# A change to a kernel

A Trainium2 kernel in Tile for eight cores. Each change is traced through the code before it is run; then its result is given, and at the end why.

## The inputs

From the reference program:

~~~python
D_MODEL = 2048
BATCH = 1
SEQ = 512
DEPTH = 1
D_MIX = D_MODEL
SSD_WIDTH = D_MIX // 2
ATT_WIDTH = D_MIX - SSD_WIDTH
SSD_HEAD_DIM = 64
SSD_HEADS = SSD_WIDTH // SSD_HEAD_DIM
SSD_GROUPS = 2
SSD_STATE = 128
SSD_CHUNK = 128
CONV_WIDTH = 4
CONV_CH = SSD_WIDTH + 2 * SSD_GROUPS * SSD_STATE
ATT_HEAD_DIM = 64
ATT_HEADS = ATT_WIDTH // ATT_HEAD_DIM
ATT_KV_HEADS = 4
ATT_GROUP = ATT_HEADS // ATT_KV_HEADS
KV_WIDTH = ATT_KV_HEADS * ATT_HEAD_DIM
CMP_BLOCK = 32
CMP_STRIDE = 16
CMP_HIDDEN = 256
SEL_BLOCK = 64
N_SELECT = 16
WINDOW = 512
Q_BLOCK = 128
N_BRANCH = 3
ROPE_THETA = 500000.0
ROPE_DIM = ATT_HEAD_DIM // 4
D_FF = -((-8 * D_MODEL) // (3 * 256)) * 256
NORM_EPS = 1e-6
NEG_INF = -1e30
FORCE_SCORE = 1e4
IN_WIDTHS = (SSD_WIDTH, CONV_CH, SSD_HEADS, ATT_WIDTH, KV_WIDTH, KV_WIDTH, KV_WIDTH, KV_WIDTH, KV_WIDTH, KV_WIDTH, ATT_HEADS * N_BRANCH)
D_IN = sum(IN_WIDTHS)
kernel_name = 'hymba_ssd_nsa_hybrid_block'
_drawn_inputs = setup_float32
def setup_float32(seed: int = 0) -> dict:
    key = jax.random.key(0)
    k = jax.random.split(key, 24)
    f32 = jnp.float32
    L = DEPTH
    def dense(kk, shape, fan_in):
        return jax.random.normal(kk, shape, f32) * fan_in ** -0.5
    def gain(kk, shape):
        return 1.0 + 0.05 * jax.random.normal(kk, shape, f32)
    dt = jnp.exp(jax.random.uniform(k[5], (L, SSD_HEADS), f32, math.log(1e-3), math.log(1e-1)))
    return {
        'x': jax.random.normal(k[0], (BATCH, SEQ, D_MODEL), f32),
        'attn_norm_w': gain(k[1], (L, D_MODEL)),
        'w_in': dense(k[2], (L, D_MODEL, D_IN), D_MODEL),
        'conv_w': dense(k[3], (L, CONV_WIDTH, CONV_CH), CONV_WIDTH),
        'conv_b': 0.01 * jax.random.normal(k[4], (L, CONV_CH), f32),
        'dt_bias': dt + jnp.log(-jnp.expm1(-dt)),
        'a_log': jnp.log(jax.random.uniform(k[6], (L, SSD_HEADS), f32, 1.0, 16.0)),
        'd_skip': 1.0 + 0.1 * jax.random.normal(k[7], (L, SSD_HEADS), f32),
        'ssd_norm_w': gain(k[8], (L, SSD_WIDTH)),
        'cmp_w1_k': dense(k[9], (L, CMP_BLOCK * ATT_HEAD_DIM, CMP_HIDDEN), CMP_BLOCK * ATT_HEAD_DIM),
        'cmp_w2_k': dense(k[10], (L, CMP_HIDDEN, ATT_HEAD_DIM), CMP_HIDDEN),
        'cmp_w1_v': dense(k[11], (L, CMP_BLOCK * ATT_HEAD_DIM, CMP_HIDDEN), CMP_BLOCK * ATT_HEAD_DIM),
        'cmp_w2_v': dense(k[12], (L, CMP_HIDDEN, ATT_HEAD_DIM), CMP_HIDDEN),
        'cmp_pe_k': 0.1 * jax.random.normal(k[13], (L, CMP_BLOCK, ATT_HEAD_DIM), f32),
        'cmp_pe_v': 0.1 * jax.random.normal(k[14], (L, CMP_BLOCK, ATT_HEAD_DIM), f32),
        'w_out': dense(k[15], (L, D_MIX, D_MODEL), D_MIX),
        'ffn_norm_w': gain(k[16], (L, D_MODEL)),
        'w_gate': dense(k[17], (L, D_MODEL, D_FF), D_MODEL),
        'w_up': dense(k[18], (L, D_MODEL, D_FF), D_MODEL),
        'w_down': dense(k[19], (L, D_FF, D_MODEL), D_FF),
        'final_norm_w': gain(k[20], (D_MODEL,)),
    }
def setup_float32(seed=0):
    import zlib
    import numpy as np
    out = dict(_drawn_inputs(seed))
    spreads = {}
    factors = {'conv_b': 6.661, 'cmp_pe_k': 33.153, 'cmp_pe_v': 3.48}
    for name, (base, spread) in spreads.items():
        noise = np.random.default_rng([zlib.crc32(name.encode()), seed]).standard_normal(out[name].shape)
        drawn = base * np.exp(spread * noise) if base else spread * noise
        out[name] = jnp.asarray(drawn.astype(out[name].dtype))
    for name, factor in factors.items():
        out[name] = (out[name] * factor).astype(out[name].dtype)
    return out
def setup_inputs():
    return {k: jnp.asarray(v).astype(jnp.bfloat16) for k, v in setup_float32(0).items()}
~~~

## The kernel

This version passes the check below. Parts that the changes do not touch are left out, as marked.

~~~python
import numpy as np
import ml_dtypes
from concourse import mybir
import concourse.bass as bass
BF = mybir.dt.bfloat16
F32 = mybir.dt.float32
ACT = mybir.ActivationFunctionType
ALU = mybir.AluOpType
AX = mybir.AxisListType
ALL = [list(range(8))]
EIGHT = ("core_a", "core_b", "hbm")
NEG = -float(2.0 ** 99)
EPS = 1e-6
EXPSET = "exp_and_others"
def input_shard_spec():
    return {
        "w_gate": (None, None, EIGHT),
        "w_up": (None, None, EIGHT),
        "w_down": (None, EIGHT, None),
        "w_out": (None, None, EIGHT),
        "dt_bias": (None, EIGHT),
        "a_log": (None, EIGHT),
        "ssd_norm_w": (None, EIGHT),
        "ffn_norm_w": (None, EIGHT),
        "final_norm_w": (EIGHT,),
    }
# ... lines 27 to 63 left out
def kernel(tc, ins, outs):
    nc = tc.nc
    V, S, G, T, SP = nc.vector, nc.scalar, nc.gpsimd, nc.tensor, nc.sync
    E = mybir.EngineType
# ... lines 68 to 74 left out
    with tc.sbuf_pool(name="ar", bufs=1) as arp, tc.sbuf_pool(name="sb", bufs=1) as sb, \
# ... lines 76 to 80 left out
        def big(shape, name):
            return pmm.tile(shape, F32, name=name, tag="mm")
        def att(shape, name):
            return pat.tile(shape, F32, name=name, tag="at")
        smb = psm.tile([128, 2, 512], BF, name="smb")
        turn = [0]
        def med(shape, dt, name):
            s_ = smb[:, turn[0]]
            turn[0] ^= 1
            n = int(np.prod(shape[1:]))
            s_ = s_[:, 0:n] if dt == BF else s_.bitcast(F32)[:, 0:n]
            if len(shape) == 3:
                return s_.rearrange("p (a b) -> p a b", a=shape[1])
            if len(shape) == 4:
                return s_.rearrange("p (a b c) -> p a b c", a=shape[1], b=shape[2])
            return s_
        xcb = pxc.tile([128, 512], F32, name="xcb")
        XOFF = {"stp": 0, "rbp": 0, "vec": 256, "hid": 320, "cpk": 384, "cpv": 384, "acp": 448, "ysq": 456, "hsp": 460, "fsp": 464}
        def xch(shape, dt, name):
            o_ = XOFF[name[:3]]
            n = int(np.prod(shape[1:]))
            s_ = xcb[:, o_:o_ + n] if dt == F32 else xcb[:, o_:o_ + n // 2].bitcast(BF)
            if len(shape) == 3:
                return s_.rearrange("p (a b) -> p a b", a=shape[1])
            if len(shape) == 4:
                return s_.rearrange("p (a b c) -> p a b c", a=shape[1], b=shape[2])
            return s_
        def run(gen):
            for _ in gen:
                pass
        def weave(*gens):
            live = list(gens)
            while live:
                for x_ in list(live):
                    if next(x_, "end") == "end":
                        live.remove(x_)
        def seq(*gens):
            for x_ in gens:
                yield from x_
        def gate(tile, dep):
            V.tensor_copy(tile, dep)
        def collect(dsts, srcs, pats, key):
            with tc.collective(replica_groups=ALL, shared_outs=list(dsts), sems=len(dsts)) as cc:
                ns = [cc.remote_dma_broadcast_einops(d, s_, remote_sem=sm_, **{key: p_}) for d, s_, p_, sm_ in zip(dsts, srcs, pats, cc.sems)]
                for d, n, sm_ in zip(dsts, ns, cc.sems):
                    cc.wait_inc(sm_, n, acquire=[d])
        def ag(dst, src):
            collect([dst], [src], ["R p f -> S p R f"], "repeat")
        S.preload_act_table_set(EXPSET)
        idt = sb.tile([128, 128], BF, name="idt")
        rowsa = sb.tile([128, 128], BF, name="rowsa")
        V.memset(rowsa[:], 0.0)
        xq = arp.tile([128, 1024], BF, name="xq", offset=82208)
# ... lines 134 to 136 left out
        cf = sb.tile([128, cf_np.shape[1]], F32, name="cf")
        wv = ins["w_in"][0].rearrange("(k p) c -> p k c", p=128)
        wt = {}
        WOFF = {"ksw": (16416, 128), "q": (20512, 128), "bc": (24608, 128), "X": (28704, 128), "dg": (32800, 8), "v": (33056, 128), "kcvc": (37152, 128), "z": (41248, 128)}
        for nm, (o_, w_) in WOFF.items():
            wt[nm] = arp.tile([128, 16, w_], BF, name="w_" + nm, offset=o_)
        def wload(nm, parts):
            c = 0
            for st, n in parts:
                SP.dma_start(out=wt[nm][:, :, c:c + n], in_=wv[:, :, bass.ds(st, n)])
                c += n
                if nm != "ksw":
                    small()
# ... lines 150 to 156 left out
        upad = {}
        for nm in "BCX":
            u = arp.tile([128, 515], BF, name="u" + nm, offset=125216 + 3072 + 1056 * "BCX".index(nm))
            V.memset(u[:, 0:3], 0.0)
            upad[nm] = u
        vpad = sb.tile([128, 4, 2, 2, 128], BF, name="vpad")
        vcmp = sb.tile([128, 2, 128], BF, name="vcmp")
        kcmp = sb.tile([128, 2, 31], BF, name="kcmp")
        kpad = sb.tile([128, 2, 2, 512], BF, name="kpad")
        pcz_ = [sb.tile([128, 2, 2, 128], BF, name=f"pcz{i}") for i in range(2)]
        prevp = sb.tile([128, 4, 2, 128], BF, name="prevp")
        xdtp = sb.tile([128, 2, 2, 2, 128], BF, name="xdtp")
        hidk = sb.tile([128, 2, 31], BF, name="hidk")
        hidv = sb.tile([128, 2, 128], BF, name="hidv")
        kcvc = sb.tile([128, 512], BF, name="kcvc")
        ksw = sb.tile([128, 512], BF, name="ksw")
        hO = sb.tile([128, 2, 512], F32, name="hO")
        aT5 = sb.tile([128, 256], BF, name="aT5")
        rows = sb.tile([128, 128], BF, name="rows")
        rows1 = sb.tile([128, 128], BF, name="rows1")
# ... lines 177 to 180 left out
        payA = arp.tile([128, 4, 128], BF, name="payA", offset=84256)
        payB = arp.tile([128, 257], F32, name="payB", offset=85280)
        payBb = payB[:].bitcast(BF)
        junk = arp.tile([128, 1024], BF, name="junk", offset=80160)
# ... lines 185 to 191 left out
        anwf = sb.tile([128, 8], F32, name="anwf")
        V.tensor_copy(anwf[:], p[:, 0:8])
        S.activation(junk[:], xq[:], ACT.Square, accum_out=payB[:, 256:257])
        V.tensor_tensor(out=payA[:], in0=xtp[0], in1=anwf[:, 0:4].unsqueeze(2).broadcast_to([128, 4, 128]), op=ALU.mult)
        V.tensor_tensor(out=payBb[:, 0:512].rearrange("p (k t) -> p k t", k=4), in0=xtp[1], in1=anwf[:, 4:8].unsqueeze(2).broadcast_to([128, 4, 128]), op=ALU.mult)
        xa = arp.tile([128, 8, 512], BF, name="xa", offset=0)
        xb = arp.tile([128, 8, 257], F32, name="xb", offset=8192)
        collect([xa[:], xb[:]], [payA[:].rearrange("p k t -> p (k t)"), payB[:]], ["R p f -> S p R f"] * 2, "repeat")
        xav = xa[:].rearrange("p (t c) f -> p c t f", c=2)
        xbv = xb[:].bitcast(BF).rearrange("p (t c) f -> p c t f", c=2)
        def xTv(c, kk, ts):
            if kk < 4:
                return xav[:, c, ts, kk * 128:kk * 128 + 128]
            return xbv[:, c, ts, (kk - 4) * 128:(kk - 4) * 128 + 128]
        KO = [(c, kk) for kk in range(8) for c in range(2)]
# ... lines 207 to 210 left out
        for nm, src, n in (("cwBC", cwv[:, 1024:1536].rearrange("w (s g c) -> w s g c", s=2, g=2)[:, :, bass.ds(g, 1), :].rearrange("w s o c -> w s (o c)"), 8),
                           ("cbBC", cbv[0, 1024:1536].rearrange("(s g c) -> s g c", s=2, g=2)[:, bass.ds(g, 1), :].rearrange("s o c -> s (o c)"), 2),
                           ("cwX", cwv[:, bass.ds(pid * 128, 128)], 4), ("cbX", cbv[:, bass.ds(pid * 128, 128)], 1),
                           ("pek", ins["cmp_pe_k"][0].rearrange("(t q) d -> t (q d)", q=2), 16), ("pev", ins["cmp_pe_v"][0].rearrange("(t q) d -> t (q d)", q=2), 16),
                           ("snw", ins["ssd_norm_w"][:, :], 1),
                           ("fnw", ins["ffn_norm_w"][0].rearrange("(k p) -> k p", p=128), 2),
# ... lines 217 to 222 left out
        def small(n=1):
            for _ in range(n):
                if smalls:
                    o_, i_ = smalls.pop(0)
                    SP.dma_start(out=o_, in_=i_)
        ubc = sb.tile([128, 256], BF, name="ubc")
        landBC = arp.tile([128, 8, 256], BF, name="landBC", offset=45344)
        cb = sb.tile([128, cb_np.shape[1]], BF, name="cb")
        def C(n, rows=128):
            o, w = off[n]
            return cb[0:rows, o:o + w]
        ones = C("ones")
        dtal = sb.tile([128, 4], BF, name="dtal")
        dskip = sb.tile([128, 1], BF, name="dskip")
        w1 = {}
        w2 = sb.tile([128, 2, 192], BF, name="w2")
        xo = sb.tile([128, 4, 256], BF, name="xo")
        for i, s_ in enumerate("kv"):
            w1[s_] = arp.tile([128, 16, 256], BF, name="w1" + s_, offset=55584 + 8192 * i)
        wo = arp.tile([128, 16, 256], BF, name="wo", offset=71968)
# ... lines 243 to 267 left out
        GOFF = {("g", 0): (80160, 256), ("u", 0): (88352, 256), ("g", 256): (96544, 384), ("u", 256): (108832, 384)}
        def load_gu(lo, dep):
            for n in "gu":
                o_, w_ = GOFF[n, lo]
                t = wgu[n, lo] = arp.tile([128, 16, w_], BF, name=f"w{n}{lo}", offset=o_)
                if n == "g":
                    gate(t[0:1, 0, 0:1], dep)
                for kk in range(2):
                    SP.dma_start(out=t[:, 8 * kk:8 * kk + 8], in_=ins["w_gate" if n == "g" else "w_up"][0].rearrange("(k p) c -> p k c", p=128)[:, 8 * kk:8 * kk + 8, lo:lo + w_])
        def load_gu5():
            wgu[5] = arp.tile([128, 16, 128], BF, name="wgu5", offset=121120)
            for i, n in enumerate(("w_gate", "w_up")):
                SP.dma_start(out=wgu[5][:, :, 64 * i:64 * i + 64], in_=ins[n][0].rearrange("(k p) c -> p k c", p=128)[:, :, 640:704])
        def rsqrt(dst, src, n, w):
            tmp = sb.tile([128, w], F32, name="rs_tmp", tag="rs_tmp", bufs=2)
            V.tensor_scalar(out=tmp[:], in0=src, scalar1=1.0 / n, scalar2=EPS, op0=ALU.mult, op1=ALU.add)
            G.tensor_tensor(out=dst, in0=tmp[:], in1=mhalf[:, 0:w], op=ALU.pow)
        def rbcast(r, nt, nm):
            p = big([128, 512], "rbp" + nm)
            for t in range(nt):
                T.matmul(p[:, t * 128:t * 128 + 128], lhsT=r[:, t:t + 1].broadcast_to([128, 128]), rhs=identf, start=True, stop=True)
            b = sb.tile([128, nt * 128], F32, name="rb" + nm)
            V.tensor_copy(b[:], p[:, 0:nt * 128])
            return b
        def silu(dst, xh, shape, P=128):
            t = sb.tile(shape, BF, name="th", tag=f"th{shape[1]}", bufs=2)
            S.activation(t[0:P], xh, ACT.Tanh)
            V.scalar_tensor_tensor(out=dst, in0=t[0:P], scalar=1.0, in1=xh, op0=ALU.add, op1=ALU.mult)
        def proj(nm, p, ts):
            for i, (c, kk) in enumerate(KO):
                T.matmul(p, lhsT=wt[nm][:, c * 8 + kk, :], rhs=xTv(c, kk, ts), start=i == 0, stop=i == 15)
                if i % 4 == 3:
                    yield
        def flat(p):
            return p[:].rearrange("p t f -> p (t f)")
        ALLT = slice(0, 4)
        H = [dict(), dict()]
        D0 = {}
        pk = big([128, 4, 128], "pj_ksw")
        run(proj("ksw", pk[:], ALLT))
        sst = sb.tile([128, 4], F32, name="sst")
        xs = xb[:].rearrange("p (t c) f -> p t c f", c=2)
        V.tensor_tensor(out=sst[:], in0=xs[:, :, 0, 256], in1=xs[:, :, 1, 256], op=ALU.add)
        rt = sb.tile([128, 4], F32, name="rt")
        rsqrt(rt[:], sst[:], 2048, 4)
        rb = rbcast(rt, 4, "x")
        V.tensor_tensor(out=ksw[:], in0=flat(pk), in1=rb[:], op=ALU.mult)
        q = sb.tile([128, 512], BF, name="q")
        qr = sb.tile([128, 512], BF, name="qr")
        pq_ = big([128, 4, 128], "pj_q")
        run(proj("q", pq_[:], ALLT))
        V.tensor_tensor(out=q[:], in0=flat(pq_), in1=rb[:], op=ALU.mult)
        pb_ = big([128, 2, 128], "pj_bc")
        run(proj("bc", pb_[:], bass.ds((pt_ % 2) * 2, 2)))
        V.tensor_tensor(out=ubc[:], in0=flat(pb_), in1=rb[:, bass.ds((pv % 2) * 256, 256)], op=ALU.mult)
# ... lines 323 to 326 left out
        vec1 = sb.tile([128, 16], F32, name="vec1")
# ... lines 328 to 330 left out
        hcb = sb.tile([128, 3], F32, name="hcb")
        V.tensor_scalar(out=hcb[:, 0:2], in0=vec1[:, 8:10], scalar1=0.5, scalar2=None, op0=ALU.mult)
        V.tensor_scalar(out=hcb[:, 2:3], in0=vec1[:, 14:15], scalar1=0.5, scalar2=None, op0=ALU.mult)
        dgs = {}
        for nm in "BCX":
            dg = arp.tile([128, 4, 128], BF, name="dg" + nm, offset=125216 + 1024 * "BCX".index(nm))
# ... lines 337 to 342 left out
        V_ = {}
        def vcol(nm):
            return V_["vec"][:, ro[nm][0]:ro[nm][0] + ro[nm][1]]
        def g_vec():
            vecp = xch([128, 128], BF, "vecp")
            T.transpose(vecp, rows[:], ident)
            V_["vec"] = sb.tile([128, 64], F32, name="vec")
            V.tensor_copy(V_["vec"][:], vecp[:, 0:64])
            yield
        tok = sb.tile([128, 4, 8], F32, name="tok")
        def g_dg():
            p = att([128, 4, 8], "dgp")
            for t in range(4):
                for i, (c, kk) in enumerate(KO):
                    T.matmul(p[:, t, :], lhsT=xTv(c, kk, t), rhs=wt["dg"][:, c * 8 + kk, :], start=i == 0, stop=i == 15)
            V.tensor_tensor(out=tok[:], in0=p[:], in1=rt[:].unsqueeze(2).broadcast_to([128, 4, 8]), op=ALU.mult)
            yield
        def g_v():
            for hf in range(2):
                p = att([128, 2, 128], f"vp{hf}")
                for t in range(2):
                    for i, (c, kk) in enumerate(KO):
                        T.matmul(p[:, t, :], lhsT=xTv(c, kk, 2 * hf + t), rhs=wt["v"][:, c * 8 + kk, :], start=i == 0, stop=i == 15)
                        if i % 8 == 7:
                            yield
                ts = slice(2 * hf, 2 * hf + 2)
                for b in range(2):
                    V.tensor_tensor(out=vpad[:, ts, b, 0, 0:64], in0=p[:, :, 64 * b:64 + 64 * b], in1=rt[:, ts].unsqueeze(2).broadcast_to([128, 2, 64]), op=ALU.mult)
                G.tensor_copy(vpad[:, ts, :, 1, 64:128], vpad[:, ts, :, 0, 0:64])
            yield
        def g_X():
            p = big([128, 4, 128], "pj_X")
            yield from proj("X", p[:], ALLT)
            V.tensor_tensor(out=upad["X"][:, 3:515], in0=flat(p), in1=rb[:], op=ALU.mult)
            yield
        def g_z():
            p = big([128, 4, 128], "pj_z")
            yield from proj("z", p[:], ALLT)
            zh = sb.tile([128, 512], BF, name="zh", tag="xh", bufs=2)
            V.scalar_tensor_tensor(out=zh[:], in0=flat(p), scalar=0.5, in1=rb[:], op0=ALU.mult, op1=ALU.mult)
            yield
            zs = sb.tile([128, 512], BF, name="zs")
            silu(zs[:], zh[:], [128, 512])
            D0["zs"] = zs
        def g_conv(nm):
            if nm != "X":
                V.tensor_copy(upad[nm][:, 3:515].rearrange("p (a b) -> p a b", a=2), landBC[:, bass.ds((pv // 4) * 4 + (2 if nm == "C" else 0), 2), :])
            p = big([128, 512], f"cv{nm}")
            for w in range(4):
                T.matmul(p[:], lhsT=dgs[nm][:, w, :], rhs=upad[nm][:, w:w + 512], start=w == 0, stop=w == 3)
            yield
            hb = hcb[:, "BCX".index(nm):"BCX".index(nm) + 1]
            th = sb.tile([128, 512], BF, name="th", tag="th512", bufs=2)
            S.activation(th[:], p[:], ACT.Tanh, scale=0.5, bias=hb)
            xh = sb.tile([128, 512], BF, name="xh", tag="xh", bufs=2)
            V.tensor_scalar(out=xh[:], in0=p[:], scalar1=0.5, scalar2=hb, op0=ALU.mult, op1=ALU.add)
            yield
            c = sb.tile([128, 512], BF, name=f"c{nm}")
            V.scalar_tensor_tensor(out=c[:], in0=th[:], scalar=1.0, in1=xh[:], op0=ALU.add, op1=ALU.mult)
            D0["c" + nm] = c
            yield
        dt = sb.tile([128, 4, 2], F32, name="dt")
        adt = sb.tile([128, 4, 2], F32, name="adt")
        gates = sb.tile([128, 4, 6], F32, name="gates")
        dskf = sb.tile([128, 1], F32, name="dskf")
        dtf = sb.tile([128, 4], F32, name="dtf")
        aex = sb.tile([128, 2], F32, name="aex")
        def dtg():
            V.tensor_copy(dtf[:], dtal[:])
            dtx = sb.tile([128, 4, 2], F32, name="dtx")
            V.tensor_tensor(out=dtx[:], in0=tok[:, :, 0:2], in1=dtf[:, 0:2].unsqueeze(1).broadcast_to([128, 4, 2]), op=ALU.add)
            dab = sb.tile([128, 4, 2], F32, name="dab")
            V.scalar_tensor_tensor(out=dab[:], in0=dtx[:], scalar=-1.0, in1=dtx[:], op0=ALU.mult, op1=ALU.max)
            S.activation(gates[:], tok[:, :, 2:8], ACT.Tanh, scale=0.5)
            S.activation(aex[:], dtf[:, 2:4], ACT.Exp)
            S.activation(dab[:], dab[:], ACT.Exp, scale=-1.0)
            S.activation(dab[:], dab[:], ACT.Ln, bias=1.0)
            S.preload_act_table_set(EXPSET)
            V.tensor_scalar(out=gates[:], in0=gates[:], scalar1=1.0, scalar2=0.5, op0=ALU.add, op1=ALU.mult)
            V.scalar_tensor_tensor(out=dt[:], in0=dtx[:], scalar=0.0, in1=dab[:], op0=ALU.max, op1=ALU.add)
            V.scalar_tensor_tensor(out=adt[:], in0=dt[:], scalar=-1.0, in1=aex[:].unsqueeze(1).broadcast_to([128, 4, 2]), op0=ALU.mult, op1=ALU.mult)
        st_prev = [None]
        def g_ssd(hf):
            c0 = 256 * hf
            BT, CT, XT = (D0["c" + n][:, c0:c0 + 256] for n in "BCX")
# ... lines 428 to 435 left out
            nega = sb.tile([128, 2, 2], F32, name=f"nega{hf}")
            V.tensor_scalar(out=nega[:], in0=acp[:], scalar1=-1.0, scalar2=None, op0=ALU.mult)
            ea = sb.tile([128, 2, 256], BF, name=f"ea{hf}", tag="s1k", bufs=5)
            S.activation(ea[:], ap[:].rearrange("p h c l -> p h (c l)"), ACT.Exp)
            decs = sb.tile([128, 2, 2], F32, name=f"decs{hf}")
            cdec = sb.tile([128, 2, 2], F32, name=f"cdec{hf}")
# ... lines 442 to 444 left out
            p = pmm.tile([128, 2, 2, 128], BF, name=f"bxt{hf}", tag="mm")
# ... lines 446 to 454 left out
            btok = sb.tile([128, 2, 128], BF, name=f"btok{hf}", tag="btok")
            S.copy(btok[:], p[:, 0])
            xd_ = xdtp[:, hf]
            xdec = sb.tile([128, 2, 2, 64], BF, name=f"xdec{hf}", tag="xdec")
# ... lines 459 to 461 left out
            de = sb.tile([128, 2, 2, 128], BF, name=f"de{hf}", tag="s1k", bufs=5)
# ... lines 463 to 468 left out
            for c in range(2):
                sl = slice(c * 128, c * 128 + 128)
                T.matmul(cbp[:, sl], lhsT=BT[:, sl], rhs=CT[:, sl], start=True, stop=True)
            yield
            mt = sb.tile([128, 2, 256], BF, name=f"mt{hf}", tag="s1k", bufs=5)
            cx = sb.tile([128, 2, 256], BF, name=f"cx{hf}", tag="s1k", bufs=5)
            V.tensor_tensor(out=cx[:], in0=CT.unsqueeze(1).broadcast_to([128, 2, 256]), in1=ea[:], op=ALU.mult)
            nst = 2 if hf == 0 else 1
            stp = xch([128, 2, 2, 64], F32, f"stp{hf}")
            for c in range(nst):
                T.matmul(stp[:, c], lhsT=btok[:, c, :], rhs=xdec[:, c], start=True, stop=True)
            yield
            V.tensor_tensor(out=mt[:], in0=cbp[:].unsqueeze(1).broadcast_to([128, 2, 256]), in1=de[:].rearrange("p h c l -> p h (c l)"), op=ALU.mult)
            for c in range(nst):
                ci = 2 * hf + c
                st = sb.tile([128, 2, 64], F32, name=f"st{ci}")
                if ci == 0:
                    V.tensor_copy(st[:], stp[:, 0])
                else:
                    for h in range(2):
                        V.scalar_tensor_tensor(out=st[:, h, :], in0=st_prev[0][:, h, :], scalar=cdec[:, c, h:h + 1], in1=stp[:, c, h, :], op0=ALU.mult, op1=ALU.add)
                for h in range(2):
                    V.tensor_copy(prevp[:, ci + 1, h, 64 * h:64 * h + 64], st[:, h])
                st_prev[0] = st
            yield
            yp = att([128, 256], f"yp{hf}")
            for c in range(2):
                ci = 2 * hf + c
                sl = slice(c * 128, c * 128 + 128)
                for h in range(2):
# ... lines 499 to 505 left out
            ysk = sb.tile([128, 256], F32, name=f"ysk{hf}", tag="ysk")
            V.scalar_tensor_tensor(out=ysk[:], in0=XT, scalar=dskf[:, 0:1], in1=yp[:], op0=ALU.mult, op1=ALU.add)
            H[hf]["ysk"] = ysk
        def g_pay(hf):
            c0 = 256 * hf
            ysk = H[hf]["ysk"]
            payt = sb.tile([128, 258], F32, name=f"pay{hf}", tag="pay", bufs=2)
            H[hf]["payt"] = payt
            yz = sb.tile([128, 256], F32, name=f"yz{hf}", tag="s1k", bufs=5)
            V.tensor_tensor(out=yz[:], in0=ysk[:], in1=D0["zs"][:, c0:c0 + 256], op=ALU.mult)
            S.activation(payt[:].bitcast(BF)[:, 0:256], yz[:], ACT.Copy, scale=vcol("snw"))
            sq = sb.tile([128, 256], BF, name=f"sq{hf}", tag="sq")
            S.activation(sq[:], yz[:], ACT.Square)
            yield
            p = xch([128, 2], F32, f"ysq{hf}")
            for t in range(2):
                T.matmul(p[:, t:t + 1], lhsT=sq[:, t * 128:t * 128 + 128], rhs=ones[:, 0:1], start=True, stop=True)
            V.tensor_copy(payt[:, 256:258], p)
            yield
        def rope(keep, p, dsts):
            a = sb.tile([128, 512], BF, name="ra", tag="ra")
            b = sb.tile([128, 512], BF, name="rbb", tag="rbb")
            V.tensor_tensor(out=b[:], in0=keep[:], in1=C("cos"), op=ALU.mult)
            V.tensor_tensor(out=a[:], in0=p[:], in1=C("sin"), op=ALU.mult)
            for lo, hi, dst in dsts:
                V.tensor_tensor(out=dst, in0=a[lo:hi], in1=b[lo:hi], op=ALU.add)
        def g_qrope():
            p = att([128, 512], "rpq")
            T.matmul(p[:], lhsT=C("swap"), rhs=q[:], start=True, stop=True)
            yield
            rope(q, p, [(0, 128, qr[:])])
            yield
        def g_krope():
            p = att([128, 512], "rpk")
            T.matmul(p[:], lhsT=C("swap"), rhs=ksw[:], start=True, stop=True)
            yield
            rope(ksw, p, [(0, 64, kpad[0:64, 0, 0, :]), (64, 128, kpad[64:128, 1, 1, :])])
            S.copy(kpad[64:128, 1, 0, :], kpad[0:64, 0, 0, :])
            S.copy(kpad[0:64, 0, 1, :], kpad[64:128, 1, 1, :])
            yield
        def g_kcvc():
            p = big([128, 4, 128], "pj_kcvc")
            yield from proj("kcvc", p[:], ALLT)
            V.tensor_tensor(out=kcvc[:], in0=flat(p), in1=rb[:], op=ALU.mult)
            yield
        kps = {}
        def g_kp():
            for i, s_ in enumerate("kv"):
                kp = kps[s_] = sb.tile([128, 16, 32], BF, name=f"kp{s_}")
                b = 64 * i
                for par in range(2):
                    for h_ in range(2):
                        src = kcvc[b:b + 64, 16 * h_:16 * h_ + 496].rearrange("p (i t q) -> p q t i", t=8, q=2)[:, par]
                        (V.tensor_copy if par else S.copy)(kp[64 * par:64 * par + 64, 8 * h_:8 * h_ + 8, 0:31], src)
                V.tensor_copy(kp[:, :, 31], vcol("pe" + s_))
            yield
        def g_hid(s_):
            p = xch([128, 2, 32], F32, f"hidp{s_}")
            for m in range(2):
                for t in range(16):
                    T.matmul(p[:, m, :], lhsT=w1[s_][:, t, m * 128:m * 128 + 128], rhs=kps[s_][:, t, :], start=t == 0, stop=t == 15)
                yield
            pb = sb.tile([128, 2], F32, name=f"pb{s_}")
            V.tensor_copy(pb[:], p[:, :, 31])
            hh = sb.tile([128, 2, 31], BF, name=f"hh{s_}", tag="hh", bufs=2)
            for m in range(2):
                V.tensor_scalar(out=hh[:, m, :], in0=p[:, m, 0:31], scalar1=pb[:, m:m + 1], scalar2=0.5, op0=ALU.add, op1=ALU.mult)
            th = sb.tile([128, 2, 31], BF, name=f"hth{s_}", tag="hth", bufs=2)
            S.activation(th[:], hh[:], ACT.Tanh)
            yield
            V.scalar_tensor_tensor(out=(hidk if s_ == "k" else hidv)[:, :, 0:31], in0=th[:], scalar=1.0, in1=hh[:], op0=ALU.add, op1=ALU.mult)
            p = xch([128, 64], F32, f"cp{s_}")
            for m in range(2):
                if s_ == "k":
                    T.matmul(p[:, 0:31], lhsT=w2[:, m, 0:128], rhs=hidk[:, m, :], start=m == 0, stop=m == 1)
                else:
                    T.matmul(p[:], lhsT=hidv[:, m, :], rhs=w2[:, m, 128:192], start=m == 0, stop=m == 1)
            yield
            for h in range(2):
                if s_ == "k":
                    V.tensor_copy(kcmp[64 * h:64 * h + 64, h, :], p[64 * h:64 * h + 64, 0:31])
                else:
                    V.tensor_copy(vcmp[:, h, 64 * h:64 * h + 64], p[:])
            yield
        def at_score(hf, h, b, qi):
            c0 = 256 * hf
            mx = sb.tile([128, 2], F32, name="mx", tag="mx", bufs=6)
            nm = sb.tile([128, 2], F32, name="nm", tag="nm", bufs=6)
            sm = sb.tile([128, 2], F32, name="sm", tag="sm", bufs=6)
            if b == 0:
                nk = 15 if hf == 0 else 31
                ps_ = att([128, 2, 32], f"sc{hf}{h}")
                for a in range(2):
                    p = ps_[:, a, 0:nk]
                    T.matmul(p, lhsT=q[:, c0 + a * 128:c0 + a * 128 + 128], rhs=kcmp[:, h, 0:nk], start=True, stop=False)
                    c_ = (2 * hf + a) * 32
                    T.matmul(p, lhsT=ident, rhs=C("cmq")[:, c_:c_ + nk], start=False, stop=True)
                V.reduce_max(mx[:], ps_[:, :, 0:nk], axis=AX.X)
                V.tensor_scalar(out=nm[:], in0=mx[:], scalar1=-0.125, scalar2=None, op0=ALU.mult)
                for a in range(2):
                    S.activation(pcz_[hf][:, h, a, 0:nk], ps_[:, a, 0:nk], ACT.Exp, scale=0.125, bias=nm[:, a:a + 1], accum_out=sm[:, a:a + 1])
                P = (None, nk)
            else:
                n = (2 * hf + qi + 1) * 128
                p = att([128, n], f"s{hf}{h}{b}{qi}")
                T.matmul(p[:], lhsT=qr[:, c0 + qi * 128:c0 + qi * 128 + 128], rhs=kpad[:, h, b - 1, 0:n], start=True, stop=False)
                T.matmul(p[:, n - 128:n], lhsT=ident, rhs=C("mqk"), start=False, stop=True)
                V.reduce_max(mx[:, 0:1], p[:], axis=AX.X)
                V.tensor_scalar(out=nm[:, 0:1], in0=mx[:, 0:1], scalar1=-0.125, scalar2=None, op0=ALU.mult)
                P = sb.tile([128, 512], BF, name="pq", tag="pq", bufs=5)
                S.activation(P[:, 0:n], p[:], ACT.Exp, scale=0.125, bias=nm[:, 0:1], accum_out=sm[:, 0:1])
            H[hf][h, b, qi] = (P, sm)
        def at_scale(hf, h, b, qi):
            P, sm = H[hf][h, b, qi]
            co = sb.tile([128, 2], F32, name="co", tag="co", bufs=6)
            if b == 0:
# ... lines 622 to 625 left out
                nk = P[1]
                V.tensor_tensor(out=pcz_[hf][:, h, :, 0:nk], in0=pcz_[hf][:, h, :, 0:nk], in1=co[:].unsqueeze(2).broadcast_to([128, 2, nk]), op=ALU.mult)
            else:
                n = (2 * hf + qi + 1) * 128
                V.reciprocal(co[:, 0:1], sm[:, 0:1])
                V.tensor_scalar(out=P[:, 0:n], in0=P[:, 0:n], scalar1=co[:, 0:1], scalar2=gates[:, 2 * hf + qi, 3 * h + b:3 * h + b + 1], op0=ALU.mult, op1=ALU.mult)
        def at_trans(hf, h, b, qi):
            P, sm = H[hf][h, b, qi]
            nb = 2 if b == 0 else 2 * hf + qi + 1
            tp = med([128, nb, 128], BF, f"tp{hf}{h}{b}{qi}")
            for a in range(nb):
                T.transpose(tp[:, a, :], pcz_[hf][:, h, a, :] if b == 0 else P[:, a * 128:a * 128 + 128], ident)
            pT = sb.tile([128, 4, 128], BF, name="pT", tag="pT", bufs=4)
            S.copy(pT[:, 0:nb], tp)
            H[hf][h, b, qi] = (pT, nb)
        def at_value(hf, h, b, qi, first, last):
            if first:
                D0["oT"] = big([128, 2, 256], "oT")
            oT = D0["oT"][:, hf]
            pT, nb = H[hf][h, b, qi]
            for ki in range(nb):
                if b == 0:
                    T.matmul(oT[:, ki * 128:ki * 128 + 128], lhsT=vcmp[:, h, :], rhs=pT[:, ki, :], start=False, stop=last and ki == nb - 1, skip_group_check=True)
                else:
                    T.matmul(oT[:, qi * 128:qi * 128 + 128], lhsT=vpad[:, ki, b - 1, h, :], rhs=pT[:, ki, :], start=first and ki == 0, stop=False, skip_group_check=True)
        NC = [(h, b, qi) for h in range(2) for b in (1, 2) for qi in range(2)]
        CM = [(0, 0, 0), (1, 0, 0)]
        UNITS = [(0, u) for u in NC] + [(1, u) for u in NC[:8]] + [(0, u) for u in CM] + [(1, u) for u in NC[8:]] + [(1, u) for u in CM]
        def g_att():
            n = len(UNITS)
            for i in range(n + 5):
                if 3 <= i < n + 3:
                    at_trans(UNITS[i - 3][0], *UNITS[i - 3][1])
                if i >= 5:
                    at_value(UNITS[i - 5][0], *UNITS[i - 5][1], i == 5, i == n + 4)
                if 1 <= i < n + 1:
                    at_scale(UNITS[i - 1][0], *UNITS[i - 1][1])
                if i < n:
                    at_score(UNITS[i][0], *UNITS[i][1])
                yield
        def mixsend(hf):
            payt = H[hf]["payt"]
            V.tensor_copy(payt[:].bitcast(BF)[:, 256:512], D0["oT"][:, hf])
            H[hf]["mixA"] = arp.tile([128, 8, 258], F32, name=f"mixA{hf}", offset=24608 + 8256 * hf)
            ag(H[hf]["mixA"][:], payt[:])
        def g_wout(hf):
            c0 = hf * 256
            mixAt = H[hf]["mixA"]
            mixA = mixAt[:].bitcast(BF)
            ys = sb.tile([128, 2], F32, name=f"ys{hf}")
            V.reduce_sum(ys[:], mixAt[:, :, 256:258].rearrange("p r t -> p t r"), axis=AX.X)
            ry = sb.tile([128, 2], F32, name=f"ry{hf}")
            rsqrt(ry[:], ys[:], 1024, 2)
            p1 = big([128, 2, 256], f"hp1{hf}")
            for m in range(2):
                for k in range(8):
                    T.matmul(p1[:, m, :], lhsT=wo[:, k, m * 128:m * 128 + 128], rhs=mixA[:, k, 0:256], start=k == 0, stop=k == 7)
                    if k % 4 == 3:
                        yield
            rby = rbcast(ry, 2, f"y{hf}")
            hs = hO[:, :, c0:c0 + 256]
            V.tensor_tensor(out=hs, in0=p1[:], in1=rby[:].unsqueeze(1).broadcast_to([128, 2, 256]), op=ALU.mult)
            yield
            p2 = big([128, 2, 256], f"hp2{hf}")
            for m in range(2):
                for t in range(2):
                    T.matmul(p2[:, m, t * 128:t * 128 + 128], lhsT=xo[:, 2 * hf + t, m * 128:m * 128 + 128], rhs=ident, start=m == 0 and t == 0, stop=False, skip_group_check=True)
                for k in range(8):
                    T.matmul(p2[:, m, :], lhsT=wo[:, 8 + k, m * 128:m * 128 + 128], rhs=mixA[:, k, 256:512], start=False, stop=k == 7, skip_group_check=True)
                    if k % 4 == 3:
                        yield
            V.tensor_tensor(out=hs, in0=p2[:], in1=hs, op=ALU.add)
            yield
            pay2t = sb.tile([128, 258], F32, name=f"payh{hf}", tag="pay", bufs=2)
            H[hf]["pay2t"] = pay2t
            pay2 = pay2t[:].bitcast(BF)
            hsq = sb.tile([128, 2, 256], BF, name=f"hsq{hf}", tag="s1k", bufs=5)
            S.activation(hsq[:], hs, ACT.Square)
            for m in range(2):
                V.tensor_scalar(out=pay2[:, m * 256:m * 256 + 256], in0=hO[:, m, c0:c0 + 256], scalar1=vcol("fnw")[:, m:m + 1], scalar2=None, op0=ALU.mult)
            yield
            p = xch([128, 2], F32, f"hsp{hf}")
            for t in range(2):
                for m in range(2):
                    T.matmul(p[:, t:t + 1], lhsT=hsq[:, m, t * 128:t * 128 + 128], rhs=ones[:, 0:1], start=m == 0, stop=m == 1)
            V.tensor_copy(pay2t[:, 256:258], p)
            vAt = arp.tile([128, 8, 258], F32, name=f"vA{hf}", offset=41120 + 8256 * hf)
            ag(vAt[:], pay2t[:])
            H[hf]["vA"] = vAt
            yield
        def g_gu(hf, js):
            D = H[hf]
# ... lines 718 to 720 left out
            for j in js:
# ... lines 722 to 737 left out
                if "rbv" not in D:
                    vs_ = sb.tile([128, 2], F32, name=f"vs{hf}")
                    V.reduce_sum(vs_[:], vAt[:, :, 256:258].rearrange("p r t -> p t r"), axis=AX.X)
                    rv = sb.tile([128, 2], F32, name=f"rv{hf}")
# ... lines 742 to 744 left out
                gu_ = sb.tile([128, 2, 256], BF, name="gu_", tag="s1k", bufs=5)
# ... lines 746 to 748 left out
                sg = sb.tile([128, 256], BF, name="sg", tag="sg", bufs=2)
                silu(sg[0:w], gh[0:w], [128, 256], w)
                a = aT5 if j == 5 else arp.tile([128, 256], BF, name=f"aT{hf}{j}", offset=125216 + 512 * j)
# ... lines 752 to 754 left out
        PCS = [(0, 128), (128, 128), (256, 128), (384, 64), (448, 64)]
        F = {}
        def g_down(pc):
# ... lines 758 to 760 left out
            stg = arp.tile([128, 16, n], BF, name=f"stg{pc}", offset=57632 + 4096 * (pc % 2))
# ... lines 762 to 773 left out
            rcv = arp.tile([128, 8, 2, n], BF, name=f"rcv{pc}", offset=65824 + 4096 * (pc % 2))
            collect([rcv[:]], [stg[:]], ["R p (S m) t -> S p R m t"], "rearrange")
            F[pc] = rcv
        def g_fin1(pc):
# ... lines 778 to 783 left out
            hfin = arp.tile([128, 2, 128], F32, name=f"hfin{pc}", offset=125216 + 2560)
            fsq = arp.tile([128, 2, 128], BF, name=f"fsq{pc}", offset=125216 + 4096)
            hfw = arp.tile([128, 2, 128], BF, name=f"hfw{pc}", offset=125216 + 3584)
# ... lines 787 to 790 left out
            payt = arp.tile([128, 129], F32, name=f"payf{pc}", offset=125216 + 4608 + 544 * (pc % 2))
# ... lines 792 to 800 left out
            fat = arp.tile([128, 8, 129], F32, name=f"fa{pc}", offset=24608 + 4160 * (pc % 2))
# ... lines 802 to 804 left out
        def g_fin2(pc):
# ... lines 806 to 808 left out
            fs = sb.tile([128, 1], F32, name=f"fs{pc}")
            V.reduce_sum(fs[0:n], fat[0:n, :, 128:129].rearrange("p r t -> p t r"), axis=AX.X)
            tmp = sb.tile([128, 1], F32, name=f"ft{pc}")
            V.tensor_scalar(out=tmp[0:n], in0=fs[0:n], scalar1=1.0 / 2048, scalar2=EPS, op0=ALU.mult, op1=ALU.add)
            rf = sb.tile([128, 1], F32, name=f"rf{pc}")
            G.tensor_tensor(out=rf[0:n], in0=tmp[0:n], in1=mhalf[0:n, 0:1], op=ALU.pow)
            fin = arp.tile([128, 8, 256], BF, name=f"fin{pc}", offset=32928 + 4096 * (pc % 2))
            V.tensor_scalar(out=fin[0:n], in0=fa[0:n, :, 0:256], scalar1=rf[0:n, 0:1], scalar2=None, op0=ALU.mult)
            SP.dma_start(out=out[t0:t0 + n, :], in_=fin[0:n].rearrange("p r f -> p (r f)"))
            yield
        def idle(n):
            for _ in range(n):
                yield
        def take(gen, n):
            for _ in range(n):
                if next(gen, "end") == "end":
                    return
                yield
        run(g_dg())
        dtg()
        weave(g_v(), seq(g_krope(), g_qrope(), g_conv("B"), g_conv("C")))
        A = g_att()
        M = seq(g_X(), g_kcvc(), g_z())
        B = seq(idle(5), g_conv("X"), g_ssd(0), g_pay(0))
        Cc = seq(idle(4), g_vec(), idle(5), g_kp(), g_hid("k"), g_hid("v"))
        weave(M, Cc, take(A, 23), B)
        mixsend(0)
        load_gu(0, H[0]["payt"][:].bitcast(BF)[0:1, 256:257])
        B = seq(g_ssd(1), g_pay(1))
        weave(A, take(B, 4))
        weave(B, g_wout(0))
# ... lines 840 to 843 left out
        wd = arp.tile([128, 6, 2048], BF, name="wd", offset=0)
# ... lines 845 to 868 left out
~~~

## The check

Each version is built for the chip and then run in the instruction-level simulator with its race detector on. The run must end, and the outputs must be finite and agree with the reference within bounds. A version can fail by a data race, a semaphore race, a deadlock, NaN or inf, wrong values, a read of memory that it has not written, or a refusal by the build. The simulator fills memory that was never written with NaN and refuses most reads of bytes that still belong to an earlier tile. Tile gives a tile its slot at its first write; tiles of one tag take their slots in the order in which the code first writes them, while other ready work may be reordered; a deadlock over slots is found when the kernel is built.

## Change 1, to the kernel above

~~~diff
--- before.py
+++ after.py
@@ -95,9 +95,9 @@
                 return s_.rearrange("p (a b c) -> p a b c", a=shape[1], b=shape[2])
             return s_
         xcb = pxc.tile([128, 512], F32, name="xcb")
-        XOFF = {"stp": 0, "rbp": 0, "vec": 256, "hid": 320, "cpk": 384, "cpv": 384, "acp": 448, "ysq": 456, "hsp": 460, "fsp": 464}
+        XOFF = {"stp": 0, "rbp": 0, "vec": 256, "hidk": 0, "hidv": 64, "cpk": 128, "cpv": 192, "acp": 448, "ysq": 456, "hsp": 460, "fsp": 464}
         def xch(shape, dt, name):
-            o_ = XOFF[name[:3]]
+            o_ = XOFF[name if name[:3] == "hid" else name[:3]]
             n = int(np.prod(shape[1:]))
             s_ = xcb[:, o_:o_ + n] if dt == F32 else xcb[:, o_:o_ + n // 2].bitcast(BF)
             if len(shape) == 3:
@@ -370,10 +370,14 @@
                     V.tensor_tensor(out=vpad[:, ts, b, 0, 0:64], in0=p[:, :, 64 * b:64 + 64 * b], in1=rt[:, ts].unsqueeze(2).broadcast_to([128, 2, 64]), op=ALU.mult)
                 G.tensor_copy(vpad[:, ts, :, 1, 64:128], vpad[:, ts, :, 0, 0:64])
             yield
-        def g_X():
-            p = big([128, 4, 128], "pj_X")
-            yield from proj("X", p[:], ALLT)
-            V.tensor_tensor(out=upad["X"][:, 3:515], in0=flat(p), in1=rb[:], op=ALU.mult)
+        def g_X(hf):
+            c0 = 256 * hf
+            p = big([128, 2, 128], f"pj_X{hf}")
+            for i, (c, kk) in enumerate(KO):
+                T.matmul(p[:], lhsT=wt["X"][:, c * 8 + kk, :], rhs=xTv(c, kk, slice(2 * hf, 2 * hf + 2)), start=i == 0, stop=i == 15)
+                if i % 8 == 7:
+                    yield
+            V.tensor_tensor(out=upad["X"][:, 3 + c0:259 + c0], in0=flat(p), in1=rb[:, c0:c0 + 256], op=ALU.mult)
             yield
         def g_z():
             p = big([128, 4, 128], "pj_z")
@@ -384,22 +388,23 @@
             zs = sb.tile([128, 512], BF, name="zs")
             silu(zs[:], zh[:], [128, 512])
             D0["zs"] = zs
-        def g_conv(nm):
+        cX = sb.tile([128, 512], BF, name="cX")
+        D0["cX"] = cX
+        def g_conv(nm, c0=0, n=512):
             if nm != "X":
                 V.tensor_copy(upad[nm][:, 3:515].rearrange("p (a b) -> p a b", a=2), landBC[:, bass.ds((pv // 4) * 4 + (2 if nm == "C" else 0), 2), :])
-            p = big([128, 512], f"cv{nm}")
+                D0["c" + nm] = sb.tile([128, 512], BF, name=f"c{nm}")
+            p = big([128, 512], f"cv{nm}{c0}")
             for w in range(4):
-                T.matmul(p[:], lhsT=dgs[nm][:, w, :], rhs=upad[nm][:, w:w + 512], start=w == 0, stop=w == 3)
+                T.matmul(p[:, 0:n], lhsT=dgs[nm][:, w, :], rhs=upad[nm][:, c0 + w:c0 + w + n], start=w == 0, stop=w == 3)
             yield
             hb = hcb[:, "BCX".index(nm):"BCX".index(nm) + 1]
             th = sb.tile([128, 512], BF, name="th", tag="th512", bufs=2)
-            S.activation(th[:], p[:], ACT.Tanh, scale=0.5, bias=hb)
+            S.activation(th[:, 0:n], p[:, 0:n], ACT.Tanh, scale=0.5, bias=hb)
             xh = sb.tile([128, 512], BF, name="xh", tag="xh", bufs=2)
-            V.tensor_scalar(out=xh[:], in0=p[:], scalar1=0.5, scalar2=hb, op0=ALU.mult, op1=ALU.add)
-            yield
-            c = sb.tile([128, 512], BF, name=f"c{nm}")
-            V.scalar_tensor_tensor(out=c[:], in0=th[:], scalar=1.0, in1=xh[:], op0=ALU.add, op1=ALU.mult)
-            D0["c" + nm] = c
+            V.tensor_scalar(out=xh[:, 0:n], in0=p[:, 0:n], scalar1=0.5, scalar2=hb, op0=ALU.mult, op1=ALU.add)
+            yield
+            V.scalar_tensor_tensor(out=D0["c" + nm][:, c0:c0 + n], in0=th[:, 0:n], scalar=1.0, in1=xh[:, 0:n], op0=ALU.add, op1=ALU.mult)
             yield
         dt = sb.tile([128, 4, 2], F32, name="dt")
         adt = sb.tile([128, 4, 2], F32, name="adt")
@@ -472,9 +477,9 @@
             yield
             mt = sb.tile([128, 2, 256], BF, name=f"mt{hf}", tag="s1k", bufs=5)
             cx = sb.tile([128, 2, 256], BF, name=f"cx{hf}", tag="s1k", bufs=5)
-            V.tensor_tensor(out=cx[:], in0=CT.unsqueeze(1).broadcast_to([128, 2, 256]), in1=ea[:], op=ALU.mult)
+            G.tensor_tensor(out=cx[:], in0=CT.unsqueeze(1).broadcast_to([128, 2, 256]), in1=ea[:], op=ALU.mult)
             nst = 2 if hf == 0 else 1
-            stp = xch([128, 2, 2, 64], F32, f"stp{hf}")
+            stp = big([128, 2, 2, 64], f"stp{hf}")
             for c in range(nst):
                 T.matmul(stp[:, c], lhsT=btok[:, c, :], rhs=xdec[:, c], start=True, stop=True)
             yield
@@ -488,7 +493,7 @@
                     for h in range(2):
                         V.scalar_tensor_tensor(out=st[:, h, :], in0=st_prev[0][:, h, :], scalar=cdec[:, c, h:h + 1], in1=stp[:, c, h, :], op0=ALU.mult, op1=ALU.add)
                 for h in range(2):
-                    V.tensor_copy(prevp[:, ci + 1, h, 64 * h:64 * h + 64], st[:, h])
+                    G.tensor_copy(prevp[:, ci + 1, h, 64 * h:64 * h + 64], st[:, h])
                 st_prev[0] = st
             yield
             yp = att([128, 256], f"yp{hf}")
@@ -549,43 +554,55 @@
             V.tensor_tensor(out=kcvc[:], in0=flat(p), in1=rb[:], op=ALU.mult)
             yield
         kps = {}
-        def g_kp():
+        def g_cmp():
             for i, s_ in enumerate("kv"):
                 kp = kps[s_] = sb.tile([128, 16, 32], BF, name=f"kp{s_}")
                 b = 64 * i
                 for par in range(2):
                     for h_ in range(2):
                         src = kcvc[b:b + 64, 16 * h_:16 * h_ + 496].rearrange("p (i t q) -> p q t i", t=8, q=2)[:, par]
-                        (V.tensor_copy if par else S.copy)(kp[64 * par:64 * par + 64, 8 * h_:8 * h_ + 8, 0:31], src)
-                V.tensor_copy(kp[:, :, 31], vcol("pe" + s_))
-            yield
-        def g_hid(s_):
-            p = xch([128, 2, 32], F32, f"hidp{s_}")
-            for m in range(2):
-                for t in range(16):
-                    T.matmul(p[:, m, :], lhsT=w1[s_][:, t, m * 128:m * 128 + 128], rhs=kps[s_][:, t, :], start=t == 0, stop=t == 15)
-                yield
-            pb = sb.tile([128, 2], F32, name=f"pb{s_}")
-            V.tensor_copy(pb[:], p[:, :, 31])
-            hh = sb.tile([128, 2, 31], BF, name=f"hh{s_}", tag="hh", bufs=2)
-            for m in range(2):
-                V.tensor_scalar(out=hh[:, m, :], in0=p[:, m, 0:31], scalar1=pb[:, m:m + 1], scalar2=0.5, op0=ALU.add, op1=ALU.mult)
-            th = sb.tile([128, 2, 31], BF, name=f"hth{s_}", tag="hth", bufs=2)
-            S.activation(th[:], hh[:], ACT.Tanh)
-            yield
-            V.scalar_tensor_tensor(out=(hidk if s_ == "k" else hidv)[:, :, 0:31], in0=th[:], scalar=1.0, in1=hh[:], op0=ALU.add, op1=ALU.mult)
-            p = xch([128, 64], F32, f"cp{s_}")
-            for m in range(2):
-                if s_ == "k":
-                    T.matmul(p[:, 0:31], lhsT=w2[:, m, 0:128], rhs=hidk[:, m, :], start=m == 0, stop=m == 1)
-                else:
-                    T.matmul(p[:], lhsT=hidv[:, m, :], rhs=w2[:, m, 128:192], start=m == 0, stop=m == 1)
-            yield
+                        (G.tensor_copy if par != i else S.copy)(kp[64 * par:64 * par + 64, 8 * h_:8 * h_ + 8, 0:31], src)
+                G.tensor_copy(kp[:, :, 31], vcol("pe" + s_))
+            yield
+            def mm(s_):
+                p = hp[s_] = xch([128, 2, 32], F32, f"hid{s_}")
+                for m in range(2):
+                    for t in range(16):
+                        T.matmul(p[:, m, :], lhsT=w1[s_][:, t, m * 128:m * 128 + 128], rhs=kps[s_][:, t, :], start=t == 0, stop=t == 15)
+            def act(s_):
+                p = hp[s_]
+                pb = sb.tile([128, 2], F32, name=f"pb{s_}")
+                V.tensor_copy(pb[:], p[:, :, 31])
+                hh = sb.tile([128, 2, 31], BF, name=f"hh{s_}")
+                for m in range(2):
+                    V.tensor_scalar(out=hh[:, m, :], in0=p[:, m, 0:31], scalar1=pb[:, m:m + 1], scalar2=0.5, op0=ALU.add, op1=ALU.mult)
+                th = sb.tile([128, 2, 31], BF, name=f"hth{s_}")
+                S.activation(th[:], hh[:], ACT.Tanh)
+                V.scalar_tensor_tensor(out=(hidk if s_ == "k" else hidv)[:, :, 0:31], in0=th[:], scalar=1.0, in1=hh[:], op0=ALU.add, op1=ALU.mult)
+            def w2mm(s_):
+                p = hp[s_] = xch([128, 64], F32, f"cp{s_}")
+                for m in range(2):
+                    if s_ == "k":
+                        T.matmul(p[:, 0:31], lhsT=w2[:, m, 0:128], rhs=hidk[:, m, :], start=m == 0, stop=m == 1)
+                    else:
+                        T.matmul(p[:], lhsT=hidv[:, m, :], rhs=w2[:, m, 128:192], start=m == 0, stop=m == 1)
+            hp = {}
+            yield
+            mm("k")
+            yield
+            act("k")
+            yield
+            mm("v")
+            w2mm("k")
+            p = hp["k"]
             for h in range(2):
-                if s_ == "k":
-                    V.tensor_copy(kcmp[64 * h:64 * h + 64, h, :], p[64 * h:64 * h + 64, 0:31])
-                else:
-                    V.tensor_copy(vcmp[:, h, 64 * h:64 * h + 64], p[:])
+                S.copy(kcmp[64 * h:64 * h + 64, h, :], p[64 * h:64 * h + 64, 0:31])
+            yield
+            act("v")
+            yield
+            w2mm("v")
+            for h in range(2):
+                S.copy(vcmp[:, h, 64 * h:64 * h + 64], hp["v"])
             yield
         def at_score(hf, h, b, qi):
             c0 = 256 * hf
@@ -627,8 +644,7 @@
                 V.tensor_tensor(out=pcz_[hf][:, h, :, 0:nk], in0=pcz_[hf][:, h, :, 0:nk], in1=co[:].unsqueeze(2).broadcast_to([128, 2, nk]), op=ALU.mult)
             else:
                 n = (2 * hf + qi + 1) * 128
-                V.reciprocal(co[:, 0:1], sm[:, 0:1])
-                V.tensor_scalar(out=P[:, 0:n], in0=P[:, 0:n], scalar1=co[:, 0:1], scalar2=gates[:, 2 * hf + qi, 3 * h + b:3 * h + b + 1], op0=ALU.mult, op1=ALU.mult)
+                G.tensor_scalar(out=P[:, 0:n], in0=P[:, 0:n], scalar1=sm[:, 0:1], scalar2=gates[:, 2 * hf + qi, 3 * h + b:3 * h + b + 1], op0=ALU.divide, op1=ALU.mult)
         def at_trans(hf, h, b, qi):
             P, sm = H[hf][h, b, qi]
             nb = 2 if b == 0 else 2 * hf + qi + 1
@@ -650,7 +666,7 @@
                     T.matmul(oT[:, qi * 128:qi * 128 + 128], lhsT=vpad[:, ki, b - 1, h, :], rhs=pT[:, ki, :], start=first and ki == 0, stop=False, skip_group_check=True)
         NC = [(h, b, qi) for h in range(2) for b in (1, 2) for qi in range(2)]
         CM = [(0, 0, 0), (1, 0, 0)]
-        UNITS = [(0, u) for u in NC] + [(1, u) for u in NC[:8]] + [(0, u) for u in CM] + [(1, u) for u in NC[8:]] + [(1, u) for u in CM]
+        UNITS = [(0, u) for u in NC] + [(1, u) for u in NC[:4]] + [(0, u) for u in CM] + [(1, u) for u in NC[4:]] + [(1, u) for u in CM]
         def g_att():
             n = len(UNITS)
             for i in range(n + 5):
@@ -828,15 +844,15 @@
         dtg()
         weave(g_v(), seq(g_krope(), g_qrope(), g_conv("B"), g_conv("C")))
         A = g_att()
-        M = seq(g_X(), g_kcvc(), g_z())
-        B = seq(idle(5), g_conv("X"), g_ssd(0), g_pay(0))
-        Cc = seq(idle(4), g_vec(), idle(5), g_kp(), g_hid("k"), g_hid("v"))
-        weave(M, Cc, take(A, 23), B)
+        M = seq(g_X(0), g_kcvc(), g_z(), g_X(1))
+        B = seq(idle(3), g_conv("X", 0, 256), g_ssd(0), g_pay(0))
+        Cc = seq(idle(3), g_vec(), idle(4), g_cmp())
+        weave(M, Cc, take(A, 19), B)
         mixsend(0)
         load_gu(0, H[0]["payt"][:].bitcast(BF)[0:1, 256:257])
-        B = seq(g_ssd(1), g_pay(1))
-        weave(A, take(B, 4))
-        weave(B, g_wout(0))
+        B = seq(g_conv("X", 256, 256), g_ssd(1), g_pay(1))
+        weave(take(A, 4), take(B, 7))
+        weave(g_wout(0), A, B)
         load_gu(256, H[0]["pay2t"][:].bitcast(BF)[0:1, 0:1])
         load_gu5()
         mixsend(1)
~~~

### Trace

1. Hunks in order.
 - `XOFF`/`xch`: columns of the single PSUM bank `xcb`; hidk 0, hidv 64, cpk 128, cpv 192.
 - `g_X(hf)`: X projection by halves, tag `mm`, writes half of `upad["X"]`.
 - `g_conv(nm, c0, n)`: partial convolution; tile `cX` made once.
 - `g_ssd`: `cx` and `prevp` copies go to G; `stp` moves from `xcb` to tag `mm`.
 - `g_cmp` replaces `g_kp`/`g_hid`: G and S copies, new phase order.
 - `at_scale`: one G divide-multiply replaces reciprocal and multiply; `co` is unwritten there.
 - `UNITS` order and the final weave counts.

2. Does a moved read precede its write in code order? Each weave round runs M, Cc, A, B. M: `g_X(0)` yields at i=7 and i=15 and after its V write: rounds 0, 1, 2. `g_kcvc` has projection yields in rounds 3–6 and writes `kcvc` in 7. `g_z` projects in 8–11, writes `zh` in 12, sets `D0["zs"]` in 13, and the same step enters `g_X(1)`, which writes `upad` in 15.
 Cc: idle in 0–2, `g_vec` in 3, idle in 4–7, `kp` copies in 8, an empty step in 9, `mm("k")` in 10, `act("k")` in 11, `mm("v")` with `w2mm("k")` and the `kcmp` copies in 12, `act("v")` in 13, `vcmp` in 14. So `kcvc` (7) and `vec` (3) precede the copies of round 8.

3. Is `kcmp` ready for the compressed scores? `UNITS` is 8 + 4 + 2 + 4 + 2 = 20. The half-0 compressed units have indices 12 and 13. `at_score` for 12 runs at i=12, round 12, and Cc stands before A in the list, so `kcmp` is written first, by one position. `at_value` for 12 runs at i=17; `vcmp` came in round 14.

4. Is `oT` half 0 complete at `mixsend(0)`? Unit 13 reaches `at_value` at i=18, and `take(A, 19)` runs i=0..18, just enough. Afterwards `take(A, 4)` gives 19..22, and `A` itself 23 and 24. `take` calls `next`, so its end does not close `A`. `NC[:4]` and `NC[4:]` cover all eight half-1 `NC` units once. The only `start=True` is at i=5, ki=0; the Trainium skill's PSUM page says first_mm clears bits over the whole bank, so each other column's first matmul overwrites and later ones add. No second start falls in that bank.

5. Is the convolution reading written columns? B idles in rounds 0–2; round 3 reads `upad[:, w:w + 256]`, w up to 3, hence columns 0..258. Columns 0..2 are memset, 3..258 were written in round 2. The second call reads 256..514; `g_X(1)` wrote 259..514 in round 15, before that B begins. `cX` columns 0:256 are written in round 5, ahead of `g_ssd(0)` in round 6; columns 256:512 ahead of `g_ssd(1)`.

6. Is `zs` set before `g_pay(0)`? The yields of `g_ssd` are partly left out. Formerly `g_ssd(0)` began in round 8 and `zs` was set in round 15; now 6 and 13. The gap is 7 in both and no hunk alters a yield of `g_ssd`, so the condition is arithmetically the same and the passing code met it.

7. Do `xcb` accumulations disturb each other? hidk spans 0..63, hidv 64..127, cpk 128..158, cpv 192..255, vec 256..319, acp from 448: disjoint. A `start=True` clears the bank's bits, so one inside an open group would break it. `mm` and `w2mm` contain no yield, so each sixteen- or two-matmul group is traced whole. Tile keeps same-bank TensorE instructions in queue order, and matmuls complete in program order by the skill's TensorE page. `w2mm("k")` after `mm("v")` clears bits, not data, so `act("v")` still reads its sums. The lookup by full name gives `hidk` and `hidv` keys; `cpk`, `cpv` use three letters.

8. Does `stp` in tag `mm` make a slot cycle? The pool's `bufs` line is left out. Formerly `oT`, `hp1` and `rbp` had to be live together, because the read of `hp1` needs `rby` from a later `big`; so at least three slots exist. `stp` is read by V ops that need `cdec` and the previous state, no later `mm` tile, so it always drains and hands its slot on. `oT` drains through A. `yp` holds an `at` slot but waits on `stp`, on `mt`, computed from `cbp`, and on SBUF work. No cycle appears. For ssd(1) nst=1, only `stp[:, 0]` is written and read.

9. Do the SBUF tags close a cycle? `pay` has two slots. `payh0` needs only half-0 mix data; `pay0` is released by its broadcast and gate, so `pay1` gets its slot whichever comes first. `s1k` keeps the order ea, de, cx, mt, yz; `hsq0` may fall between, and depends on the mix, not on `yz1`; `ea1` leaves once `cx1` is computed.

10. Are the G operands legal? `cx`, `ea`, `CT`, `st`, `prevp`, `kcvc`, `vec`, `P`, `sm` and `gates` all lie in SBUF; none in PSUM. The two pointer scalars are both F32. The divide gives P / sum × gate, the former value. Whether every ALU op exists on G the Trainium skill does not say; `pow` is already used there. With `par != i`, G takes the copies 0..63 → 64..127 and 64..127 → 0..63, thus shifting partitions. Starts 0 and 64 are whole quadrants. The GPSIMD page warns of a Pool read of partitions another core wrote in the preceding Pool instruction; `kcvc` is written by V and `kp` is read by TensorE, with Tile waits. The shift itself is a remaining doubt, not a shown fault. S copies of `kcmp`/`vcmp` from PSUM keep partitions; S may read PSUM. `co` untouched takes no slot.

11. Does a collective overwrite weights still read? `mixA0` covers 24608..32863, over `w_X` (28704..32799). `g_X(1)` reads end in round 14, and `mixsend(0)` is traced after the weave, with its output's readiness tied to those readers. `wd` comes later still. `upad["X"]` and `dgX` are last read by the second convolution, before any `aT` write.

12. No fault was found. The riskiest new access is the read of `kcmp` at i=12, closed by Cc preceding A in `weave(M, Cc, take(A, 19), B)`; next is the partition-shifting G copy. The forecast is a pass.

Verdict before the run: it passes the check (chance of passing: 84 in 100).

### Result

The version was refused by the build.

~~~text
AssertionError: tensor_scalar on nc.gpsimd: op0=divide and op1=mult must each be one of bypass, add, subtract, mult, max, min, is_equal, is_gt, is_ge, is_le, is_lt, the Pool engine's TENSOR_SCALAR op set (neuron-cc: NCC_IXCG966 "Instruction engine check failed (Pool)"; a bit-vector op pair is a Vector-engine-only form there, NCC_IBIR766). not_equal and the bit-vector ops run on nc.vector.tensor_scalar; divide, pow, mod and abs_max on neither engine's tensor_scalar
~~~

## Trying a fix

The build refuses the `G.tensor_scalar` in the `else` branch of `at_scale`: its `op0=ALU.divide` is outside the Pool set that the message lists, while `op1=ALU.mult` is inside it. The change merged `V.reciprocal(co[:, 0:1], sm[:, 0:1])` and the V multiply into this one line, so `sm` became a divisor. The kernel's existing `ALU.pow` on G stands in `tensor_tensor`, so step 10's precedent does not carry over; moving the line to `V.tensor_scalar` would not help, since the message denies divide there too. A repair can supply 1 / `sm` before a Pool multiply pair. `co` is still allocated just above, and `V.reciprocal` was in the passing version. The large multiply can therefore stay on G. No other printed `G.tensor_scalar` exists, and the other new G calls are copies and a `tensor_tensor` with `mult`.

~~~diff
--- before.py
+++ after.py
@@ -645,5 +645,6 @@
             else:
                 n = (2 * hf + qi + 1) * 128
-                G.tensor_scalar(out=P[:, 0:n], in0=P[:, 0:n], scalar1=sm[:, 0:1], scalar2=gates[:, 2 * hf + qi, 3 * h + b:3 * h + b + 1], op0=ALU.divide, op1=ALU.mult)
+                V.reciprocal(co[:, 0:1], sm[:, 0:1])
+                G.tensor_scalar(out=P[:, 0:n], in0=P[:, 0:n], scalar1=co[:, 0:1], scalar2=gates[:, 2 * hf + qi, 3 * h + b:3 * h + b + 1], op0=ALU.mult, op1=ALU.mult)
         def at_trans(hf, h, b, qi):
             P, sm = H[hf][h, b, qi]
~~~

Both operations are now in the Pool set, both scalars are F32 in SBUF, and Tile makes G wait for the reciprocal. `co` takes one of its six slots again, as in the passing version, and is released by the multiply. The refusal came while the kernel was being built, so it may have hidden a slot cycle around `stp` in tag `mm`, or trouble with the partition-shifting G copies in `g_cmp`. The order of events found no such fault, so a pass is likelier. Chance of passing: 77 in 100.

The patched version deadlocked.

~~~text
concourse.bass_interp.DeadlockException: Deadlock detected!
Tile mixA0_1159 (needed by I-1160, InstRemoteDMABroadcastHostgenTriggerAnt from kernel.py::123) is waiting for a slot of tag 'offset=24608 bytes=8256 bufs=1 align_bytes=32' of pool 'ar' (bufs=1); live tiles on the bytes of that tag's free slots: w_X_134.
Tile stp0_866 (needed by I-867, InstMatmult from kernel.py::484) is waiting for a slot of tag 'mm' of pool 'pmm' (bufs=3); all of that tag's slots are held by cbp0_805, oT_654, pj_z_730.
If the tiles on a line above must be live at the same time, raise bufs= for their tag or give some of them another tag.
If tiles on the same bytes must be live at the same time, give one of them other bytes, for example with offset= or a larger ring window.
[cut]
~~~

### A second try, on top of the first

The first fault is gone; one that it hid now shows. `stp0` is refused because tag `mm` has three slots, held by `cbp0`, `oT` and `pj_z`. `oT` stays live until `mixsend(1)`. `cbp0` is released by `mt`, traced after the `stp0` matmuls, and `pj_z` by `zh`, traced in round 12. The numbering puts `stp0` likely in round 10, so the last `proj("z")` matmuls and the score matmuls that V awaits likely stand behind it on T. `mixA0` on `w_X` follows: `g_X(1)` has not run. The output is cut. The `big` call for `stp` set this off. It must leave `mm` without meeting live `hidk` and `hidv`. Columns 192 to 447 of `xcb` serve: `vecp` was read in round 3, and `cpv` is written in round 14.

~~~diff
--- before.py
+++ after.py
@@ -96,5 +96,5 @@
             return s_
         xcb = pxc.tile([128, 512], F32, name="xcb")
-        XOFF = {"stp": 0, "rbp": 0, "vec": 256, "hidk": 0, "hidv": 64, "cpk": 128, "cpv": 192, "acp": 448, "ysq": 456, "hsp": 460, "fsp": 464}
+        XOFF = {"stp": 192, "rbp": 0, "vec": 256, "hidk": 0, "hidv": 64, "cpk": 128, "cpv": 192, "acp": 448, "ysq": 456, "hsp": 460, "fsp": 464}
         def xch(shape, dt, name):
             o_ = XOFF[name if name[:3] == "hid" else name[:3]]
@@ -480,5 +480,5 @@
             G.tensor_tensor(out=cx[:], in0=CT.unsqueeze(1).broadcast_to([128, 2, 256]), in1=ea[:], op=ALU.mult)
             nst = 2 if hf == 0 else 1
-            stp = big([128, 2, 2, 64], f"stp{hf}")
+            stp = xch([128, 2, 2, 64], F32, f"stp{hf}")
             for c in range(nst):
                 T.matmul(stp[:, c], lhsT=btok[:, c, :], rhs=xdec[:, c], start=True, stop=True)
~~~

`stp` needs 256 columns, 192 + 256 = 448, and ends where `acp` starts. It asks for no `mm` slot, so `mt` and `zh` can free theirs; later `hp10` and `rbpy0` fit beside `oT` once `mt1` frees `cbp1`. The new overlap with `cpv` is safe only if `st` is traced before round 14, which the placing of `stp0` makes likely. Another slot cycle in the cut message, or the shifted G copies, could still fail it. Chance of passing: 77 in 100.

The patched version passed the check.

The last run confirms the two repairs together; the patched version was not run on a chip. Together they cure both reported faults and give up the fused divide and `stp` in `mm`. "It must leave `mm`" is too strong: the message also offers another tag for some of the holders. "safe only if" is too: `stp0` wholly after the `vcmp` copies would serve. The message names the three holders, but why `cbp0` and `pj_z` could not finish is inferred: the message is cut, and the queue order rested on left-out lines.

## Why change 1 failed

Each op of a `tensor_scalar` must belong to the set of the engine that runs it. The rule comes from the build's message, and an op allowed in a Pool `tensor_tensor` gains nothing by it. Before the change these units made a separate reciprocal and multiplied twice.

The second rule is about slots: a slot is freed only after the last use of its tile, so when all slots of a tag are held, at least one holder must be able to reach its last use without the tile that waits. Before the change `stp` was a view of `xcb`, which is allocated once, and asked for no slot.

On a chip. The build refuses this version, so no program exists and nothing reaches a chip.

The trace in hindsight. Step 10 reached the right line and asked the right question, then closed it with "`pow` is already used there". In `rsqrt` and `g_fin2` that `pow` is a `G.tensor_tensor`, a different instruction. What was assumed is that an op allowed in one Pool instruction is allowed in another. The printed code held a hint: no `tensor_scalar` printed from before the change divides.

Step 8 counted at least three slots, which holds, but it asked whether `stp` drains once it has a slot, and of the three holders it looked only at `oT`. "`oT` drains through A" is not enough either: its last read is in `mixsend(1)`, far behind `stp0`. "No cycle appears" needed the other half: which tiles hold all three slots when `stp0` asks, and whether at least one of them can finish without it.

Step 12 put the risk at the read of `kcmp` and at the partition-shifting Pool copy; the patched version keeps both and passes.

To carry over. When a change moves or fuses work into a `tensor_scalar`, check each op against the set that this instruction accepts on that engine; a use of the op in `tensor_tensor` does not vouch for it. When it moves a tile into a shared tag, check also that at least one of the tiles holding the slots can finish while the new one waits.
